# A change to a kernel

A Trainium2 kernel in raw Bass. Each change is traced through the code before it is run; then its result is given, and at the end why.

## The inputs

From the reference program:

~~~python
D_MODEL = 2048
BATCH = 1
SEQ = 256
DEPTH = 2
DEC_BATCH = 8
DEC_SEQ = 1
PAST_LEN = 2048
PAGE_SIZE = 128
MIX_WIDTH = D_MODEL
N_MEM = 256
MEM_HEADS = 4
MEM_HEAD_DIM = 128
MEM_WIDTH = MEM_HEADS * MEM_HEAD_DIM
TOK_WIDTH = MIX_WIDTH - MEM_WIDTH
FOX_HEAD_DIM = 128
FOX_HEADS = TOK_WIDTH // FOX_HEAD_DIM
RWKV_HEAD_DIM = 64
RWKV_HEADS = TOK_WIDTH // RWKV_HEAD_DIM
DECAY_LORA = 96
ICLR_LORA = 96
SHIFT_DIM = 3 * TOK_WIDTH + DECAY_LORA + ICLR_LORA
FOX_IN = 3 * TOK_WIDTH + FOX_HEADS + MEM_WIDTH + MIX_WIDTH
RWKV_IN = SHIFT_DIM + MEM_WIDTH + MIX_WIDTH
FOX_SPLITS = (TOK_WIDTH, 2 * TOK_WIDTH, 3 * TOK_WIDTH, 3 * TOK_WIDTH + FOX_HEADS, 3 * TOK_WIDTH + FOX_HEADS + MEM_WIDTH)
RWKV_SPLITS = (SHIFT_DIM, SHIFT_DIM + MEM_WIDTH)
SHIFT_SPLITS = (TOK_WIDTH, 2 * TOK_WIDTH, 3 * TOK_WIDTH, 3 * TOK_WIDTH + DECAY_LORA)
N_FOX_LAYERS = (DEPTH + 1) // 2
N_RWKV_LAYERS = DEPTH // 2
Q_BLOCK = 128
RMS_EPS = 1e-6
GN_EPS = 64e-5
NEG_INF = -1e30
~~~

The reference program's inputs, by name, type and shape:

~~~text
x_prompt: float32 [1, 256, 2048]
x_sample: float32 [8, 1, 2048]
cache_fox_k: float32 [1, 160, 128, 12, 128]
cache_fox_v: float32 [1, 160, 128, 12, 128]
cache_fox_logf: float32 [1, 160, 128, 12]
cache_mem_k: float32 [2, 8, 256, 4, 128]
cache_mem_v: float32 [2, 8, 256, 4, 128]
state_rwkv_wkv: float32 [1, 8, 24, 64, 64]
state_rwkv_shift: float32 [1, 8, 1, 4800]
page_table: int32 [8, 16]
mem_prompt: float32 [1, 256, 2048]
g_pre: float32 [2, 2048]
g_post: float32 [2, 2048]
g_mem: float32 [2, 2048]
w_mem: float32 [2, 2048, 1024]
w_o: float32 [2, 2048, 2048]
fox_w_in: float32 [1, 2048, 7180]
fox_b_f: float32 [1, 12]
rwkv_w_in: float32 [1, 2048, 7360]
rwkv_mu: float32 [1, 4800]
rwkv_w0: float32 [1, 1536]
rwkv_w_w2: float32 [1, 96, 1536]
rwkv_a0: float32 [1, 1536]
rwkv_w_a2: float32 [1, 96, 1536]
rwkv_k_k: float32 [1, 1536]
rwkv_k_a: float32 [1, 1536]
rwkv_r_k: float32 [1, 1536]
rwkv_ln_w: float32 [1, 1536]
rwkv_ln_b: float32 [1, 1536]
~~~

## The kernel

This version passes the check below. Parts that the changes do not touch are left out, as marked.

~~~python
from contextlib import ExitStack
import numpy as np
import concourse.bass as bass
from concourse import mybir
F32 = mybir.dt.float32
I32 = mybir.dt.int32
ALU = mybir.AluOpType
ACT = mybir.ActivationFunctionType
AX = mybir.AxisListType
P = 128
D = 2048
KT = D // P
NPR = 256
NS = 8
T = NPR + NS
NT = NPR // P
FH = 12
# ... lines 18 to 22 left out
LORA = 96
SHT = 38
U = 256
# ... lines 26 to 33 left out
AR = 11930
SCALE = 128.0 ** -0.5
EXPM = float(np.exp(-0.5))
RMS_EPS = 1e-6
# ... lines 38 to 40 left out
C_ID, C_ONE, C_BO, C_TRI, C_CAUS = 0, 128, 384, 512, 640
C_I64 = 768
C_REV = C_I64 + 64
C_N = C_REV + 128
# ... lines 45 to 70 left out
UNITS = [("wq", n, "q", 2 * n) for n in range(6)] + [("wqm0", n, "qm", 2 * n) for n in range(2)]
# ... lines 72 to 76 left out
    for name, unit, kind in (("wkv", 2 * n, "k"), ("wkv", 2 * n + 1, "v")):
# ... lines 78 to 100 left out
M_WO0 = 2 * len(UNITS)
UNITS += [("wo0", n, "wo", 2 * n) for n in range(8)]
M_OF = {(u[2], u[3] + t): 2 * n + t for n, u in enumerate(UNITS) for t in range(2)}
M_LORA, M_QM1, M_RKV, M_G1, M_WO1 = 88, 90, 94, 130, 146
U_LORA, U_QM1, U_G1, U_WO1 = 44, 46, 48, 56
# ... lines 106 to 108 left out
STREAMS = (0, 1, 2, 3, MS, 4, 5, 6, 7)
# ... lines 110 to 122 left out
CST = [sum(NCH[:n]) for n in range(N_STREAMS + 1)]
# ... lines 124 to 126 left out
        at_ = KST[n_ - 1] + 4 + 2 * c_ if c_ < 3 else KST[n_] + c_ - 3
        SPREAD_AT.setdefault(at_, []).append((n_, c_))
# ... lines 129 to 135 stand in the diff
for n_ in range(N_STREAMS):
    V_COPIES.append(c_)
# ... lines 138 to 151 left out
def trunk_step(nc, I, O):
    ctx = ExitStack()
    with ctx:
        def sb(name, shape, dt=F32):
            return ctx.enter_context(nc.sbuf_tensor(name, shape, dt))
        sems = {}
        def sem(name):
            if name not in sems:
                sems[name] = ctx.enter_context(nc.semaphore(name))
            return sems[name]
        xT = sb("xT", [P, KT, T])
        qT = xT
        hT = sb("hT", [P, KT, T])
        oT = sb("oT", [P, KT, T])
        gT = sb("gT", [P, KT, T])
        wring = sb("wring", [P, 2, KT * U])
        kvr = sb("kvr", [P, 2 * (RUNIT + VUNIT)])
        cst = sb("cst", [P, C_N])
# ... lines 170 to 178 left out
        arena = sb("arena", [P, AR])
        class Region:
            def __init__(self, ap, size):
                self.ap, self.size, self.at = ap, size, 0
            def take(self, *shape, parts=P):
                n = int(np.prod(shape))
                a = self.ap[0:parts, self.at:self.at + n]
                self.at += n
                assert self.at <= self.size, (self.at, self.size)
                if len(shape) == 1:
                    return a
                names = "abcd"[:len(shape)]
                return a.rearrange(f"p ({' '.join(names)}) -> p {' '.join(names)}",
                                   **{x: s for x, s in zip(names, shape)})
        psum = ctx.enter_context(nc.psum_tensor("psum", [P, 8, 512], F32))
        A, B, Wp, Y = (psum[:, n, :] for n in (2, 3, 4, 7))
# ... lines 195 to 203 left out
        ones = cst[:, C_ONE:C_ONE + P]
# ... lines 205 to 212 left out
        r0 = Region(arena, AR)
        DS = r0.take(NS * PAGES * FH)
        qb = r0.take(2, FH * P)
# ... lines 216 to 221 stand in the diff
        ov = r0.take(4 * P)
        dm = r0.take(2, NPR, parts=FH)
        dT = r0.take(NPR, parts=FH)
        fpT = r0.take(T, parts=FH)
        ftmp = r0.take(T, parts=FH)
        frow = r0.take(NT, FH)
        rs = r0.take(T)
# ... lines 229 to 234 left out
        m12 = r0.take(1)
        dg = r0.take(32)
        ps = r0.take(32)
        rdenM = r0.take(NS, MH)
        o1M = r0.take(NS, MH)
# ... lines 240 to 251 stand in the diff
        qT1 = r1.take(MH, T)
        wlT = r1.take(2, T)
# ... lines 254 to 256 left out
        sx = r1.take(3, T)
# ... lines 258 to 279 left out
        shout = r1.take(SHT, 1 + NS)
        S1, Ps1, mx1, dg1, ps1, mb1, rden1 = (r1.take(8) for _ in range(7))
# ... lines 282 to 287 stand in the diff
        Pp1 = rg.take(2, NPR)
        PT1 = rg.take(2, NPR)
        rg1 = Region(gflat, KT * T)
# ... lines 291 to 298 left out
        yT = rg1.take(T)
# ... lines 300 to 308 left out
        gpre = lambda l: gvec[:, 0, l, :]
        gpost = lambda l: gvec[:, 1, l, :]
# ... lines 311 to 317 left out
            def do(self, ins):
                self.n += 1
                ins.then_inc(self.s, 1)
                self.eng.wait_ge(self.s, val(self.i, self.per, self.n))
# ... lines 322 to 327 left out
        near = nc.dram_tensor("near", (4, 8, BLK * BLK), F32, kind="Internal").ap()
        solvedU = nc.dram_tensor("solved_u", (4, 8, BLK * BLK), F32, kind="Internal").ap()
        solvedT = nc.dram_tensor("solved_t", (4, 8, BLK * BLK), F32, kind="Internal").ap()
# ... lines 331 to 337 stand in the diff
                dst = wring[:, slot, :]
                if isinstance(index, int):
# ... lines 340 to 343 left out
            def units(arr, count, m0):
                with sp.Fori(0, count // 2) as i:
                    for j in range(2):
                        index = sp.snap(i * 2 + j)
                        sp.wait_ge(sem("p_done"), val(i, 4, m0 + 2 * j - 2))
                        unit(arr, index, j)
            for u, (name, index, kind, first) in enumerate(UNITS):
                if u >= 2:
                    sp.wait_ge(sem("p_done"), 2 * u - 2)
                unit(I[name], index, u % 2, "w0_full")
                if u == 1:
                    sp.dma_start(gflat[:, 0:KT * NMEM], I["memT"].rearrange("p k t -> p (k t)")).then_inc(sem("mem_in"), 16)
                    sp.dma_start(bf[:, :], I["bf"]).then_inc(sem("vec_in2"), 16)
                    sp.dma_start(muL[:, :], I["muL"]).then_inc(sem("vec_in2"), 16)
                    sp.dma_start(lnv[:, :, :].rearrange("p a b -> p (a b)"), I["lnv"]).then_inc(sem("vec_in2"), 16)
                    sp.dma_start(shL[:, :, :], I["shL"]).then_inc(sem("vec_in2"), 16)
                if (kind, first) == ("k", 0):
                    sp.wait_ge(sem("p_done"), M_OF["m0", 7] + 1)
                    sp.dma_start(gflat[:, 0:KT * NMEM], I["memT"].rearrange("p k t -> p (k t)")).then_inc(sem("mem_in2"), 16)
                if (kind, first) == ("wo", 2):
# ... lines 364 to 366 left out
                    sp.dma_start(xT[:, :, :], I["xT"]).then_inc(sem("x_in2"), 16)
            sp.wait_ge(sem("p_done"), M_LORA - 2)
            unit(I["wl"], 0, 0)
            sp.wait_ge(sem("p_done"), M_LORA)
            unit(I["wl"], 1, 1)
            sp.wait_ge(sem("p_done"), M_LORA + 1)
            unit(I["wqm1"], 0, 0)
            sp.wait_ge(sem("p_done"), M_LORA + 2)
# ... lines 375 to 383 left out
            sp.wait_ge(sem("p_done"), M_QM1 + 4)
# ... lines 385 to 405 left out
                    sp.wait_ge(sem("p_done"), M_RKV + 3 * (o + 2))
# ... lines 407 to 412 left out
        def _(pool):
# ... lines 414 to 458 left out
        def _(pe):
            mm = nc.tensor.matmul
            def tile(m, rhs, n):
                u, t, slot = m // 2, m % 2, m // 2 % 2
                if t == 0:
                    pe.wait_ge(sem(f"w0_full{slot}"), 16 * (u // 2 + 1))
                w = wring[:, slot, :].rearrange("p (k n) -> p k n", k=KT)
                pe.wait_ge(sem("p_free"), m + 1)
# ... lines 467 to 472 stand in the diff
                    w = wring[:, j, 0:KT * tiles * width].rearrange("p (k n) -> p k n", k=KT)
                    for t in range(tiles):
                        m = m0 + j * tiles + t
                        pe.wait_ge(sem("p_free"), val(i, 2 * tiles, m + 1))
                        for k in range(KT):
                            last = mm(psum[0:width, m % 2, 0:n], w[:, k, t * width:(t + 1) * width], rhs[:, k, 0:n],
                                      start=(k == 0), stop=(k == KT - 1))
                        last.then_inc(sem("p_done"), 1)
            def sum_squares(o, buf, n):
                for k in range(KT):
                    if k % 4 == 0:
                        pe.wait_ge(sem("n_sq"), 4 * o + k // 4 + 1)
                    last = mm(A[:, 0:n], ones, buf[:, k, 0:n], start=(k == 0), stop=(k == KT - 1))
                last.then_inc(sem("n_ss"), 1)
# ... lines 487 to 508 left out
            def weigh(o, values, causal, PTw):
# ... lines 510 to 514 left out
                mm(Y[:, q0:NPR], values[:, 0, :], PTw[:, 0, q0:NPR], start=True, stop=False)
                mm(Y[:, q0:NPR], values[:, 1, :], PTw[:, 1, q0:NPR], start=False, stop=True).then_inc(sem("at_y"), 1)
            def forget(n):
                if n == 0:
# ... lines 519 to 535 stand in the diff
                for t in range(NT):
                    last = nc.tensor.transpose(B[:, t * P:(t + 1) * P], mvT[:, h, t * P:(t + 1) * P], ident)
                last.then_inc(sem("mr_t"), 1)
            def value_rows(n):
                pe.wait_ge(sem("p_free"), M_OF["v", 2 * n + 1] + 1 + 2)
                pe.wait_ge(sem(B_FREE["vr", n][0]), B_FREE["vr", n][1])
# ... lines 542 to 546 left out
            def self_scores():
# ... lines 548 to 550 left out
                mm(Y[:, FH * NS:2 * FH * NS], cst[0:FH, C_ONE:C_ONE + P], fd.rearrange("p h s -> p (h s)"),
                   start=True, stop=True).then_inc(sem("self_y"), 1)
            def step(name, *at):
                if name == "unit":
                    _, _, kind, first = UNITS[at[0]]
# ... lines 556 to 562 stand in the diff
                elif name == "f":
                    forget(at[0])
                elif name == "mr":
                    memory_rows(*at)
                elif name == "vr":
                    value_rows(at[0])
                elif name == "self":
                    self_scores()
                elif name == "S":
                    h = at[0] - MH
                    if h < 0:
                        if at[0] == 0:
                            pe.wait_ge(sem("p_free"), M_OF["m0", 3] + 1 + 2)
                            pe.wait_ge(sem("lf_d"), 3)
                        scores(at[0], kmT[:, at[0], :], qT[:, FH + at[0], 0:NPR], False)
                    else:
                        pe.wait_ge(sem("p_free"), M_OF["k", h // 2 * 2 + 1] + 1 + 2)
                        scores(at[0], kvp[:, h % 2, 0:NPR], qT[:, h, 0:NPR], True)
                elif name == "T":
                    pe.wait_ge(sem(B_FREE["T", at[0]][0]), B_FREE["T", at[0]][1])
                    turn_weights(at[0], at[0] >= MH, Pp)
# ... lines 584 to 590 stand in the diff
                        pe.wait_ge(sem("vr_out"), (at[0] - MH) // 2 + 1)
                        weigh(at[0], vrow[:, at[0] % 2, :, :], True, PT)
            def spread_queries(n, c):
                x, nth = STREAMS[n], CST[n] + c
                pe.wait_ge(sem("qb_c"), nth)
                if nth == 0:
                    pe.wait_ge(sem("lf_d"), 3)
                if x == MS and c == 0:
                    pe.wait_ge(sem("p_free"), M_OF["qm", 3] + 1 + 2)
# ... lines 600 to 603 left out
            def largest(n):
# ... lines 605 to 607 left out
                nc.tensor.transpose(A[0:nh, 0:P], mx[:, 0:nh], ident).then_inc(sem("sm_mt"), 1)
            def spread_largest(n):
                nh = 32 if STREAMS[n] == MS else FH
                pe.wait_ge(sem("sm_dg"), n + 1)
                mm(A[:, 256:256 + nh], cst[0:nh, C_ONE:C_ONE + P], dg[0:nh, 0:nh], start=True, stop=True).then_inc(sem("sm_mb"), 1)
            def denominators(n):
                nh = 32 if STREAMS[n] == MS else FH
                pe.wait_ge(sem("sm_ps"), n + 1)
                mm(A[:, 256:256 + nh], ones, ps[:, 0:nh], start=True, stop=True).then_inc(sem("sm_den"), 1)
# ... lines 617 to 645 left out
            def memory_samples():
                with pe.Fori(0, NS // 2) as i:
                    for j in range(2):
                        pe.wait_ge(sem("ms_qd"), val(i, 2, j + 1))
                        mm(Wp, ones, qd1, start=True, stop=True).then_inc(sem("ms_qb"), 1)
                        pe.wait_ge(sem("ms_mx"), val(i, 2, j + 1))
                        nc.tensor.transpose(B[0:MH, 0:P], mx1[:, 0:MH], ident).then_inc(sem("ms_mt"), 1)
# ... lines 653 to 656 left out
                        mm(A[:, 256:256 + MH], ones, ps1[:, 0:MH], start=True, stop=True).then_inc(sem("ms_den"), 1)
                        pe.wait_ge(sem(f"v_full{j}"), val(i, 16, 16 * (NK // VRING + 1)))
                        for g in range(2):
                            for h in range(MH):
                                last = mm(Y[:, h:h + 1], vring[:, j, g * 512 + h * P:g * 512 + (h + 1) * P],
                                          Ps1[:, g * MH + h:g * MH + h + 1],
                                          start=(g == 0 and h == 0), stop=(g == 1), skip_group_check=True)
# ... lines 664 to 672 stand in the diff
                    pe.wait_ge(sem("pt_in"), 48)
                    for h in range(FH):
                        last = mm((Wp, Xp, Vp)[h // 4][:, h % 4 * P:(h % 4 + 1) * P], LF[:, h:PAGE_W:FH], cst[:, C_REV:C_REV + P],
                                  start=True, stop=True)
                    last.then_inc(sem("lf_t"), 1)
                if u == 4:
                    pe.wait_ge(sem("lf_fs"), 1)
                    for c in range(3):
                        out, cols = (Wp, Xp, Vp)[c], slice(c * 512, (c + 1) * 512)
                        mm(out, cst[:, C_TRI:C_TRI + P], lfT[:, cols], start=True, stop=False)
                        mm(out, ones, Fs[:, cols], start=False, stop=True).then_inc(sem("d_t"), 1)
            pe.wait_ge(sem("p_free"), M_OF["q", 11] + 1 + 2)
            for c in range(FH // 4):
                spread_queries(0, c)
            for slot in range(SLOTS):
# ... lines 688 to 699 left out
                for x in SLOT_STEPS[slot]:
                    step(*x)
                for x in SPREAD_AT.get(slot, ()):
                    spread_queries(*x)
            turn_outputs(*V_ENDS[SLOTS])
# ... lines 705 to 714 stand in the diff
                o = MH + FH + h
                if h == 0:
# ... lines 717 to 721 left out
            def turn_of(o):
# ... lines 723 to 725 left out
                def project_part(n):
# ... lines 727 to 731 left out
                    if n % 4 == 0:
                        pe.wait_ge(sem("p_free"), m + 1)
# ... lines 734 to 736 left out
                    if n % 4 == 3:
                        last.then_inc(sem("p_done"), 1)
# ... lines 739 to 796 left out
                def level_d(n):
# ... lines 798 to 802 left out
                    for q in range(4):
                        x, at0, W = X[:, q // 2, :], (q % 2) * 256, Wsb[:, q * P:(q + 1) * P]
                        if n == 0:
                            U = TU16[:, q, P:2 * P]
# ... lines 807 to 908 left out
            with pe.Fori(0, 4) as i:
                project(i, U_G1, M_G1, hT, T)
# ... lines 911 to 917 stand in the diff
            act.dma_start(wfb, I["wf"]).then_inc(sem("wf_in"), 16)
            act.sem_inc(sem("p_free"), 2)
            def tile_out(i, per, m, dst, n, func=ACT.Copy, scale=1.0, width=P, then=None):
                act.wait_ge(sem("p_done"), val(i, per, m + 1))
                ac(dst, psum[0:width, m % 2, 0:n], func, scale=scale).then_inc(sem("p_free"), 1)
            def dyn(buf, i, k):
                return buf[:, bass.ds(i + k, 1), :].rearrange("p a t -> p (a t)")
# ... lines 925 to 930 stand in the diff
                    act.wait_ge(sem("stored_mem"), 32)
                    act.wait_ge(sem("mr_t"), MH)
                act.wait_ge(sem("p_done"), m + 1)
                ac(kmT[:, n, :] if n < MH else mvT[:, n - MH, :], psum[:, m % 2, 0:NMEM], ACT.Copy).then_inc(sem("p_free"), 1)
                if n == 2 * MH - 1:
                    act.wait_ge(sem("p_free"), m + 1 + 2)
                    act.dma_start(O["mk"][layer], kmT[:, :, :].rearrange("p h t -> p (h t)")).then_inc(sem("stored_mem"), 16)
                    act.dma_start(O["mv"][layer], mvT.rearrange("p h t -> p (h t)")).then_inc(sem("stored_mem"), 16)
            def kv_tile(kind, m, n):
# ... lines 940 to 945 left out
                act.wait_ge(sem("p_done"), m + 1)
                ac(kvp[:, b, :], psum[:, m % 2, 0:T], ACT.Copy)
                ac((kS, vS)[kind == "v"][:, n, :], psum[:, m % 2, NPR:T], ACT.Copy).then_inc(sem("p_free"), 1)
                if j == 1:
                    act.wait_ge(sem("p_free"), m + 1 + 2)
# ... lines 951 to 959 left out
            def turned(o, causal, PTw):
                act.wait_ge(sem("at_t"), o + 1)
                act.wait_ge(sem("at_y"), o)
                if causal:
                    ac(PTw[:, 0, :], B[:, 0:NPR], ACT.Copy)
                    ac(PTw[:, 1, P:NPR], B[:, NPR + P:2 * NPR], ACT.Copy).then_inc(sem("at_pt"), 1)
                else:
                    ac(PTw[:, :, :].rearrange("p a t -> p (a t)"), B[:, :], ACT.Copy).then_inc(sem("at_pt"), 1)
            def weighed(o, dst):
                act.wait_ge(sem("at_y"), o + 1)
                ac(dst, Y[:, 0:NPR], ACT.Copy).then_inc(sem("at_o"), 1)
            def step(name, *at):
                if name == "unit":
                    _, _, kind, first = UNITS[at[0]]
                    for t in range(2):
                        m, n = 2 * at[0] + t, first + t
                        if kind in ("m0", "m1"):
                            memory_tile(int(kind[1]), m, n)
                        elif kind in ("k", "v"):
                            kv_tile(kind, m, n)
                        elif kind == "g":
                            if n == 0:
                                act.wait_ge(sem("p_done"), M_MEM1 + 1)
                            tile_out(None, 1, m, gT[:, n, :], T, func=ACT.Silu)
# ... lines 984 to 1001 stand in the diff
                    if layer:
                        act.wait_ge(sem("at_y"), MH)
                    ac(vmr[:, :, h, :], B[:, 0:NPR].rearrange("p (t n) -> p t n", t=NT), ACT.Copy).then_inc(sem("mr_out"), 1)
                elif name == "vr":
                    act.wait_ge(sem("vr_t"), at[0] + 1)
                    act.wait_ge(sem("at_y"), MH + 2 * at[0] if at[0] else 0)
                    ac(vrow, B.rearrange("p (h t n) -> p h t n", h=2, t=NT), ACT.Copy).then_inc(sem("vr_out"), 1)
                elif name == "S":
                    exponents(at[0], at[0] >= MH, Pp, nm, rsum)
                elif name == "T":
                    turned(at[0], at[0] >= MH, PT)
                elif name == "O":
                    weighed(at[0], oT[:, at[0] - MH if at[0] >= MH else FH + at[0], 0:NPR])
            def queries_out(n, c):
                x, nth = STREAMS[n], CST[n] + c
                act.wait_ge(sem("qb_t"), nth + 1)
# ... lines 1018 to 1023 left out
                ac(qb[:, n % 2, c % 3 * 512:(c % 3 + 1) * 512], Wp, ACT.Copy).then_inc(sem("qb_c"), 1)
            def keys_exponents(n):
# ... lines 1026 to 1028 left out
                if STREAMS[n] == MS:
                    ac(PM[:, 0:64], SM.rearrange("p t c -> p (t c)"), ACT.Exp).then_inc(sem("sm_e"), 1)
# ... lines 1031 to 1056 left out
            for u in range(6):
# ... lines 1058 to 1060 left out
                if u == 2:
                    act.wait_ge(sem("lf_t"), 1)
                    act.wait_ge(sem("n_ss"), 2)
# ... lines 1064 to 1066 left out
                if u == 4:
                    for c in range(3):
                        act.wait_ge(sem("d_t"), c + 1)
                        ac(DS.rearrange("p (n h) -> p h n", h=FH)[:, 4 * c:4 * c + 4, :],
                           (Wp, Xp, Vp)[c].rearrange("p (h n) -> p h n", h=4), ACT.Copy).then_inc(sem("lf_d"), 1)
            for c in range(FH // 4):
                queries_out(0, c)
            nth = 0
            for slot in range(SLOTS + 1):
# ... lines 1076 to 1086 left out
                for x in SPREAD_AT.get(slot, ()):
                    queries_out(*x)
            act.wait_ge(sem("mg_in"), 1)
            ac(e1, e1, ACT.Exp)
# ... lines 1091 to 1101 stand in the diff
            act.wait_ge(sem("lr_s"), 1)
            ac(wlT[0:LORA, 0, :], sx[0:LORA, 0, :], ACT.Tanh)
            ac(wlT[0:LORA, 1, :], sx[0:LORA, 1, :], ACT.Copy).then_inc(sem("lr_out"), 1)
# ... lines 1105 to 1112 left out
            def turn_of(o):
# ... lines 1114 to 1121 left out
                def projected(t):
# ... lines 1123 to 1129 left out
                    act.wait_ge(sem("p_done"), m + 1)
                    ac(pb[:, t, 1:T + 1], psum[:, m % 2, 0:T], ACT.Copy)
                    ac(shout[:, 3 * (o + 2) + t, :], psum[:, m % 2, NPR - 1:T], ACT.Copy)
                    ac(pm[:, t, :], psum[:, m % 2, 0:T], ACT.Copy, scale=om[:, b, t:t + 1]).then_inc(sem("p_free"), 1)
# ... lines 1134 to 1172 left out
                if prepare:
# ... lines 1174 to 1178 left out
                    ac(lw[:, NPR:T], lw[:, NPR:T], ACT.Exp, scale=-EXPM).then_inc(sem("ex_out"), 1)
# ... lines 1180 to 1194 left out
                if prepare:
                    act.wait_ge(sem("ss_out"), o + 2)
                    act.dma_start(O["ws"][o + 1], s0[:, a, :]).then_inc(sem(f"pair_stored{a}"), 16)
                if solve:
                    act.wait_ge(sem("st_out"), o + 1)
                    act.dma_start(O["wp"][o], ST).then_inc(sem("pair_stored_p"), 16)
# ... lines 1201 to 1203 left out
            act.dma_start(O["sh"], shout[:, :, :].rearrange("p a b -> p (a b)")).then_inc(sem("stored_sh"), 16)
            act.wait_ge(sem("pair_done"), RP)
            with act.Fori(0, 4) as i:
# ... lines 1207 to 1219 stand in the diff
                act.wait_ge(sem(f"pair_stored{j}"), 16 * RP // 2)
            act.wait_ge(sem("pair_stored_p"), 16 * RP)
        @block.vector
        def _(dve):
            v_ = nc.vector
            tt, ts, stt = v_.tensor_tensor, v_.tensor_scalar, v_.scalar_tensor_tensor
# ... lines 1226 to 1231 stand in the diff
                dve.wait_ge(sem("n_ss"), o + 1)
                ts(buf[:, 0:n], A[:, 0:n], 1.0 / D, RMS_EPS, ALU.mult, ALU.add).then_inc(sem("n_ms"), 1)
                dve.wait_ge(sem("n_rt"), o + 1)
                ch.do(v_.reciprocal(buf[:, 0:n], buf[:, 0:n]))
            def scaled_rows(dst, src, n, g, buf):
# ... lines 1237 to 1242 stand in the diff
                for t in range(NT):
                    nk = P * (t + 1) if causal else NMEM
                    last = v_.tensor_reduce(nm_[:, t:t + 1], Xp[:, t * NPR:t * NPR + nk], AX.X, ALU.max, negate=True)
                last.then_inc(sem("at_m"), 1)
            def weights(o, causal, Pw, rsum_, rinv_):
                dve.wait_ge(sem("at_e"), o + 1)
                ch.do(v_.reciprocal(rinv_, rsum_))
                for t in range(NT):
                    nk = P * (t + 1) if causal else NMEM
                    last = ts(Pw[:, t, 0:nk], Pw[:, t, 0:nk], rinv_[:, t:t + 1], None, ALU.mult)
                last.then_inc(sem("at_p"), 1)
            def decays_of(o):
# ... lines 1255 to 1261 stand in the diff
                ts(dm[:, 1, :], dT, sel, -1.0, ALU.mult, ALU.mult).then_inc(sem("at_in"), 1)
# ... lines 1263 to 1278 stand in the diff
                    weights(at[0], at[0] >= MH, Pp, rsum, rinv)
                    if at[0] >= MH:
                        decays_of(at[0] + 1)
                elif name == "dm":
                    decays_of(at[0])
                elif name == "mn":
                    dve.wait_ge(sem("mem_in2"), 16)
# ... lines 1286 to 1292 stand in the diff
                    dve.wait_ge(sem("self_y"), 1)
                    v_.tensor_copy(selfS.rearrange("p h s -> p (h s)"), Y[:, 0:FH * NS])
                    v_.tensor_copy(fS.rearrange("p h s -> p (h s)"), Y[:, FH * NS:2 * FH * NS]).then_inc(sem("self_out"), 1)
                elif name == "gp":
                    c = at[0]
                    dve.wait_ge(sem("p_free"), M_OF["g", 4 * c + 3] + 1 + 2)
                    dve.wait_ge(sem("at_o"), MH + FH)
                    tt(gT[:, 4 * c:4 * c + 4, 0:NPR], oT[:, 4 * c:4 * c + 4, 0:NPR], gT[:, 4 * c:4 * c + 4, 0:NPR],
                       ALU.mult).then_inc(sem("gp_out"), 1)
# ... lines 1302 to 1377 left out
            def memory_samples():
                with dve.Fori(0, NS // 2) as i:
                    ch.enter(i, 2 * 3)
                    for j in range(2):
                        s = i * 2 + (NPR + j)
                        q = qT1[:, :, bass.ds(s, 1)]
                        tt(qd1.rearrange("p (h n) -> p h n", h=MH), ident.unsqueeze(1).to_broadcast([P, MH, P]),
                           q.to_broadcast([P, MH, P]), ALU.mult).then_inc(sem("ms_qd"), 1)
# ... lines 1386 to 1397 left out
                        ts(dg1[0:MH, 0:MH], ident[0:MH, 0:MH], m121[0:MH, 0:1], None, ALU.mult).then_inc(sem("ms_dg"), 1)
# ... lines 1399 to 1401 left out
                        tt(s3, s3, mb1[:, 0:MH].unsqueeze(1).to_broadcast([P, 2, MH]), ALU.subtract).then_inc(sem("ms_sub"), 1)
                        dve.wait_ge(sem("ms_e"), val(i, 2, j + 1))
                        v_.tensor_reduce(ps1[:, 0:MH], Ps1.rearrange("p (g h) -> p h g", h=MH), AX.X, ALU.add).then_inc(sem("ms_ps"), 1)
# ... lines 1405 to 1410 left out
            def gated(n, samples):
                dve.wait_ge(sem("ms_free"), samples + 2)
                dve.wait_ge(sem("p_free"), n)
# ... lines 1414 to 1438 stand in the diff
            v_.memset(Ps[:, :, PAGES * FH:], 0.0)
            ch.do(v_.memset(starts, 1.0))
            ch.do(v_.memset(starts.rearrange("p (n g) -> p n g", g=PAGES)[:, :, 0:1], 0.0))
            inverse_root(1, NMEM, rsm)
# ... lines 1443 to 1445 left out
            tt(Fs, Fs, lfT, ALU.subtract).then_inc(sem("lf_fs"), 1)
            for slot in range(SLOTS):
# ... lines 1448 to 1460 left out
                for x in SLOT_STEPS[slot]:
                    step(*x)
            merge()
# ... lines 1464 to 1473 stand in the diff
                p_ = p_[0:rows_, :]
                cur = p_[:, 1:T + 1]
                tt(df[0:rows_, 0:NPR], p_[:, 0:NPR], cur[:, 0:NPR], ALU.subtract)
                ch.do(tt(df[0:rows_, NPR:T], prev, cur[:, NPR:T], ALU.subtract))
                ch.do(stt(sx[0:rows_, x, :], df[0:rows_, :], mu, cur, ALU.mult, ALU.add))
                return v_.tensor_copy(dst, p_[:, NPR:T + 1])
            dve.wait_ge(sem("p_free"), M_LORA + 2 + 2)
# ... lines 1481 to 1485 left out
            dve.wait_ge(sem("p_free"), M_QM1 + 4 + 2)
# ... lines 1487 to 1491 left out
            def turn_of(o):
# ... lines 1493 to 1513 left out
                    dve.wait_ge(sem("p_free"), M_RKV + 3 * (o + 1) + 3 + 2)
# ... lines 1515 to 1610 left out
                if solve:
                    dve.wait_ge(sem("y_y"), 2 * o + 1)
                    stt(S0p, Xp[:, 256:256 + P], sc4[:, b, 1:2], blockones, ALU.mult, ALU.mult).then_inc(sem("st_in"), 1)
                if prepare:
                    dve.wait_ge(sem("z_y"), 3 * (o + 1) + 1)
                    ch.do(tt(zt, x3(A), bs(bb), ALU.mult))
                    dve.sem_inc(sem("z_used"), 1)
# ... lines 1618 to 1620 left out
                    dve.sem_inc(sem("z_used"), 1)
                    tt(s3, s3, zt, ALU.add).then_inc(sem("ss_out"), 1)
# ... lines 1623 to 1627 left out
                    v_.tensor_reduce(ys[:, a, :], x3(Z[:, 1, :]), AX.X, ALU.add).then_inc(sem("prepared"), 1)
                if solve:
# ... lines 1630 to 1632 left out
                    v_.tensor_copy(yT[:, NPR:T], ys[:, b, :]).then_inc(sem("gn_in"), 1)
                    dve.wait_ge(sem("pair_stored_p"), 16 * o)
                    dve.wait_ge(sem("st_in"), o + 1)
                    ch.do(tt(ST, S0p, Xp[:, 256 + P:512], ALU.add))
                    stt(ST, ST, sc4[:, b, 3:4], blockones, ALU.mult, ALU.mult).then_inc(sem("st_out"), 1)
            dve.wait_ge(sem("masks_in"), 16)
# ... lines 1639 to 1645 stand in the diff
    import concourse.bacc as bacc
    from concourse.bass_utils import run_bass_kernel_spmd as run
    x = {k: np.asarray(v) for k, v in inputs.items()}
    def tiles(a):
# ... lines 1650 to 1657 left out
    A_["xT"] = tiles(np.concatenate([x["x_prompt"][0], x["x_sample"][:, 0]], 0).T)
# ... lines 1659 to 1666 left out
    at = 3 * tw + FH
# ... lines 1668 to 1673 left out
    at = 3 * tw + 2 * LORA
# ... lines 1675 to 1701 left out
    arrays, I, O = {}, {}, {}
    for n, a in A_.items():
        a = np.ascontiguousarray(a)
        arrays["in_" + n] = a
        I[n] = nc.dram_tensor("in_" + n, a.shape, mybir.dt.from_np(a.dtype), kind="ExternalInput").ap()
    for n, shape in _OUTS.items():
        O[n] = nc.dram_tensor("out_" + n, shape, F32, kind="ExternalOutput").ap()
# ... lines 1709 to 1726 left out
~~~

## The check

Each version is built for the chip and then run in the instruction-level simulator with its race detector on. The run must end, and the outputs must be finite and agree with the reference within bounds. A version can fail by a data race, a semaphore race, a deadlock, NaN or inf, wrong values, a read of memory that it has not written, or a refusal by the build. The simulator fills memory that was never written with NaN and refuses most reads of bytes that still belong to an earlier tile.

## Change 1, to the kernel above

~~~diff
--- before.py
+++ after.py
@@ -129,7 +129,7 @@
 B_FREE, b_ = {}, None
 for x_ in STEPS0:
     after_ = {"mr": lambda l, h: ("mr_out", l * MH + h + 1), "T": lambda o: ("at_pt", o + 1),
-              "vr": lambda n: ("vr_out", n + 1), "f": lambda n: ("f_row", 1) if n == 1 else None}.get(x_[0])
+              "vr": lambda n: ("vr_out", n + 1), "f": lambda n: ("f_act", 3) if n == 1 else None}.get(x_[0])
     if after_ and after_(*x_[1:]):
         B_FREE[x_], b_ = b_, after_(*x_[1:])
 V_ENDS, V_COPIES, c_ = {}, [], 0
@@ -216,6 +216,7 @@
         S = r0.take(2, PAGES * FH)
         Ps = r0.take(2, PAGES * FH + 24)
         kvp = r0.take(4, T)
+        evict_at = r0.at
         vrow = r0.take(2, NT, P)
         Pp = r0.take(2, NPR)
         PT = r0.take(2, NPR)
@@ -240,12 +241,17 @@
         nm = r0.take(2)
         rsum = r0.take(2)
         rinv = r0.take(2)
+        gsq = r0.take(KT)
         prod = mvT[:, 0, 0:FH * NS].rearrange("p (h s) -> p h s", h=FH)
         fd = ftmp[:, 0:FH * NS].rearrange("p (h s) -> p h s", h=FH)
         fS = mvT[:, 1, 0:FH * NS].rearrange("p (h s) -> p h s", h=FH)
         LF = DS
         lfT, Fs = oflat[:, 0:PAGE_W], oflat[:, PAGE_W:2 * PAGE_W]
         starts = qb[:, 1, :]
+        re = Region(arena[:, evict_at:evict_at + 4 * 512], 4 * 512)
+        sq0 = re.take(2, T)
+        acc0, accg, accx, prx, inv2 = (re.take(T) for _ in range(5))
+        inss, rsx = rs, sq0[:, 0, :]
         rm = Region(qb[:, 1, :], PAGE_W)
         mf, mall, e1, e2, den, num = (rm.take(FH, NS) for _ in range(6))
         r1 = Region(arena, AR)
@@ -282,6 +288,7 @@
         m121 = r1.take(1)
         nm1, rsum1, rinv1 = (r1.take(2) for _ in range(3))
         rs1 = r1.take(T)
+        sq1, acc1 = sx[:, 0:2, :], sx[:, 2, :]
         rg = Region(gflat, KT * T)
         qd1 = rg.take(MH * P)
         qb1 = rg.take(MH * P)
@@ -331,7 +338,8 @@
         block = ctx.enter_context(nc.Block())
         @block.sync
         def _(sp):
-            sp.dma_start(xT[:, :, :], I["xT"]).then_inc(sem("x_in"), 16)
+            for c in range(4):
+                sp.dma_start(xT[:, 4 * c:4 * c + 4, :], I["xT"][:, 4 * c:4 * c + 4, :]).then_inc(sem(f"x_quarter{c}"), 16)
             sp.dma_start(cst[:, :], I["consts"]).then_inc(sem("const_in"), 16)
             sp.dma_start(gvec[:, :, :, :].rearrange("p a l k -> p (a l k)"), I["gvec"]).then_inc(sem("vec_in"), 16)
             def unit(arr, index, slot, full="w_full"):
@@ -467,6 +475,30 @@
                 for k in range(KT):
                     last = mm(psum[:, m % 2, 0:n], w[:, k, t * P:(t + 1) * P], rhs[:, k, 0:n], start=(k == 0), stop=(k == KT - 1))
                 last.then_inc(sem("p_done"), 1)
+            def norm_tile(m, after, n):
+                u, t, slot = m // 2, m % 2, m // 2 % 2
+                if t == 0:
+                    pe.wait_ge(sem(f"w0_full{slot}"), 16 * (u // 2 + 1))
+                w = wring[:, slot, :].rearrange("p (k n) -> p k n", k=KT)
+                pe.wait_ge(sem("p_free"), m + 1)
+                for k in range(KT):
+                    if k % 4 == 0:
+                        pe.wait_ge(sem("h_out"), after + k // 4 + 1)
+                    last = mm(psum[:, m % 2, 0:n], w[:, k, t * P:(t + 1) * P], hT[:, k, 0:n], start=(k == 0), stop=(k == KT - 1))
+                last.then_inc(sem("p_done"), 1)
+            def lora_tiles(after):
+                for t in range(2):
+                    pe.wait_ge(sem(f"w_full{t}"), 16)
+                    pe.wait_ge(sem("p_free"), M_LORA + t + 1)
+                for k in range(KT):
+                    if k % 4 == 0:
+                        pe.wait_ge(sem("h_out"), after + k // 4 + 1)
+                    for t in range(2):
+                        m = M_LORA + t
+                        w = wring[:, t, 0:KT * LORA].rearrange("p (k n) -> p k n", k=KT)
+                        last = mm(psum[0:LORA, m % 2, 0:T], w[:, k, :], hT[:, k, :], start=(k == 0), stop=(k == KT - 1))
+                        if k == KT - 1:
+                            last.then_inc(sem("p_done"), 1)
             def project(i, base_u, m0, rhs, n, width=P, tiles=2, srcs=None):
                 for j in range(2):
                     pe.wait_ge(sem(f"w_full{j}"), val(i, 16, 16 * ((base_u - U_LORA) // 2 + 1)))
@@ -519,17 +551,17 @@
                     pe.wait_ge(sem("wf_in"), 16)
                     for k in range(KT):
                         last = mm(Y[0:FH, 0:T], wfb[:, k, :], hT[:, k, :], start=(k == 0), stop=(k == KT - 1))
-                    last.then_inc(sem("f_y"), 1)
+                    last.then_inc(sem("f_mm"), 1)
                 elif n == 1:
-                    pe.wait_ge(sem("f_out"), 1)
+                    pe.wait_ge(sem("f_vec"), 2)
                     for t in range(NT):
                         last = nc.tensor.transpose(B[:, t * FH:(t + 1) * FH], fpT[:, t * P:(t + 1) * P], ident[0:FH, 0:FH])
-                    last.then_inc(sem("f_t"), 1)
+                    last.then_inc(sem("f_mm"), 1)
                 else:
-                    pe.wait_ge(sem("f_row"), 1)
+                    pe.wait_ge(sem("f_act"), 3)
                     mm(Y[0:FH, 0:P], frow[:, 0, :], cst[:, C_TRI:C_TRI + P], start=True, stop=False)
                     mm(Y[0:FH, 0:P], frow[:, 1, :], ones, start=False, stop=True)
-                    mm(Y[0:FH, P:2 * P], frow[:, 1, :], cst[:, C_TRI:C_TRI + P], start=True, stop=True).then_inc(sem("d_y"), 1)
+                    mm(Y[0:FH, P:2 * P], frow[:, 1, :], cst[:, C_TRI:C_TRI + P], start=True, stop=True).then_inc(sem("f_mm"), 1)
             def memory_rows(layer, h):
                 pe.wait_ge(sem("p_free"), M_OF[f"m{layer}", MH + h] + 1 + 2)
                 pe.wait_ge(sem(B_FREE["mr", layer, h][0]), B_FREE["mr", layer, h][1])
@@ -556,7 +588,7 @@
                     for t in range(2):
                         if kind in ("m0", "m1"):
                             if t == 0:
-                                pe.wait_ge(sem("n_out"), 2 if kind == "m0" else 3)
+                                pe.wait_ge(sem("n_out"), 1 if kind == "m0" else 2)
                             tile(2 * at[0] + t, memv, NMEM)
                         else:
                             tile(2 * at[0] + t, hT, T)
@@ -584,7 +616,7 @@
                 elif name == "O":
                     if at[0] < MH:
                         if at[0] == 0:
-                            pe.wait_ge(sem("d_out"), 1)
+                            pe.wait_ge(sem("f_act"), 4)
                             pe.wait_ge(sem("mr_out"), MH)
                         weigh(at[0], vmr[:, :, at[0], :], False, PT)
                     else:
@@ -664,9 +696,12 @@
                         last.then_inc(sem("ms_pv"), 1)
             pe.wait_ge(sem("const_in"), 16)
             sum_squares(0, hT, T)
-            pe.wait_ge(sem("n_out"), 1)
             for u in range(6):
-                step("unit", u)
+                if u == 0:
+                    norm_tile(0, 0, T)
+                    tile(1, hT, T)
+                else:
+                    step("unit", u)
                 if u == 1:
                     sum_squares(1, oT, NMEM)
                 if u == 2:
@@ -705,10 +740,10 @@
             pe.wait_ge(sem("u_out"), 1)
             for m in range(M_WO0, M_WO0 + 16):
                 tile(m, gT, T)
-            sum_squares(2, hT, T)
-            sum_squares(3, hT, T)
-            pe.wait_ge(sem("n_out"), 5)
-            project(None, U_LORA, M_LORA, hT, T, width=LORA, tiles=1)
+            for n, (out, total) in enumerate(((A, acc0), (B, accg), (Wp, accx))):
+                pe.wait_ge(sem("n_acc"), n + 1)
+                mm(out[:, 0:T], ones, total, start=True, stop=True).then_inc(sem("n_ss"), 1)
+            lora_tiles(4)
             project(None, U_QM1, M_QM1, hT, T)
             pe.wait_ge(sem("p_free"), M_QM1 + 4 + 2)
             for h in range(MH):
@@ -911,7 +946,8 @@
             pe.wait_ge(sem("u_out"), 2)
             with pe.Fori(0, 4) as i:
                 project(i, U_WO1, M_WO1, gT, T)
-            sum_squares(4, hT, T)
+            pe.wait_ge(sem("n_acc"), 4)
+            mm(A[:, 0:T], ones, acc1, start=True, stop=True).then_inc(sem("n_ss"), 1)
         @block.scalar
         def _(act):
             ac = nc.scalar.activation
@@ -925,6 +961,13 @@
             def root(o, buf):
                 act.wait_ge(sem("n_ms"), o + 1)
                 ac(buf, buf, ACT.Sqrt).then_inc(sem("n_rt"), 1)
+            def output_tile(layer, m, n):
+                sq, nth = (sq0, sq1)[layer], 16 * layer + n
+                act.wait_ge(sem("p_done"), m + 1)
+                ac(oT[:, n, :], psum[:, m % 2, 0:T], ACT.Copy, scale=gpost(layer)[:, n:n + 1])
+                if n >= 2:
+                    act.wait_ge(sem("sq_used"), nth - 1)
+                ac(sq[:, n % 2, :], psum[:, m % 2, 0:T], ACT.Square).then_inc(sem("p_free"), 1)
             def memory_tile(layer, m, n):
                 if layer and n == 0:
                     act.wait_ge(sem("at_s"), MH)
@@ -984,18 +1027,18 @@
                         else:
                             tile_out(None, 1, m, qT[:, n if kind == "q" else FH + n, :], T, scale=SCALE)
                 elif name == "f" and at[0] == 0:
-                    act.wait_ge(sem("f_abs"), 1)
-                    ac(ftmp, ftmp, ACT.Exp, scale=-1.0).then_inc(sem("f_e"), 1)
-                    act.wait_ge(sem("f_e"), 1)
-                    ac(ftmp, ftmp, ACT.Ln, bias=1.0).then_inc(sem("f_ln"), 1)
-                    act.wait_ge(sem("f_out"), 1)
+                    act.wait_ge(sem("f_vec"), 1)
+                    ac(ftmp, ftmp, ACT.Exp, scale=-1.0).then_inc(sem("f_act"), 1)
+                    act.wait_ge(sem("f_act"), 1)
+                    ac(ftmp, ftmp, ACT.Ln, bias=1.0).then_inc(sem("f_act"), 1)
+                    act.wait_ge(sem("f_vec"), 2)
                     act.dma_start(O["lf"], fpT).then_inc(sem("stored_lf"), 16)
                 elif name == "f" and at[0] == 1:
-                    act.wait_ge(sem("f_t"), 1)
-                    ac(frow.rearrange("p t h -> p (t h)"), B[:, 0:NT * FH], ACT.Copy).then_inc(sem("f_row"), 1)
+                    act.wait_ge(sem("f_mm"), 2)
+                    ac(frow.rearrange("p t h -> p (t h)"), B[:, 0:NT * FH], ACT.Copy).then_inc(sem("f_act"), 1)
                 elif name == "f":
-                    act.wait_ge(sem("d_y"), 1)
-                    ac(dT, Y[0:FH, 0:NPR], ACT.Copy).then_inc(sem("d_out"), 1)
+                    act.wait_ge(sem("f_mm"), 3)
+                    ac(dT, Y[0:FH, 0:NPR], ACT.Copy).then_inc(sem("f_act"), 1)
                 elif name == "mr":
                     layer, h = at
                     act.wait_ge(sem("mr_t"), layer * MH + h + 1)
@@ -1091,11 +1134,13 @@
             ac(e2, e2, ACT.Exp).then_inc(sem("mg_e"), 1)
             act.wait_ge(sem("u_out"), 1)
             for n in range(16):
-                tile_out(None, 1, M_WO0 + n, oT[:, n, :], T)
-            root(2, rs)
+                output_tile(0, M_WO0 + n, n)
+            act.wait_ge(sem("n_ms"), 3)
+            ac(rsx, inv2, ACT.Sqrt).then_inc(sem("n_rt"), 1)
+            act.wait_ge(sem("n_ms"), 4)
+            ac(inv2, inv2, ACT.Sqrt).then_inc(sem("n_rt"), 1)
             act.wait_ge(sem("stored_kv"), 32 * FH // 2)
             act.wait_ge(sem("stored_mem"), 64)
-            root(3, rs)
             act.wait_ge(sem("lr_free"), 1)
             for t in range(2):
                 tile_out(None, 2, M_LORA + t, pb[0:LORA, t, 1:T + 1], T, width=LORA)
@@ -1207,13 +1252,14 @@
                 for t in range(4):
                     tile_out(i, 4, M_G1 + t, dyn(gT, i * 4, t), T, func=ACT.Silu)
             act.wait_ge(sem("u_out"), 2)
-            with act.Fori(0, 4) as i:
-                for t in range(4):
-                    tile_out(i, 4, M_WO1 + t, dyn(oT, i * 4, t), T)
+            for n in range(16):
+                output_tile(1, M_WO1 + n, n)
             root(4, rs1)
-            act.wait_ge(sem("x_out"), 2)
-            act.dma_start(O["yT"], xT[:, :, :].rearrange("p k t -> p (k t)")).then_inc(sem("stored_y"), 16)
-            act.wait_ge(sem("stored_y"), 16)
+            for c in range(4):
+                act.wait_ge(sem("x_out"), c + 1)
+                act.dma_start(O["yT"][:, 4 * c * T:(4 * c + 4) * T], xT[:, 4 * c:4 * c + 4, :].rearrange("p k t -> p (k t)"))\
+                    .then_inc(sem("stored_y"), 16)
+            act.wait_ge(sem("stored_y"), 64)
             act.wait_ge(sem("stored_lf"), 16)
             act.wait_ge(sem("stored_sh"), 16)
             for j in range(2):
@@ -1226,6 +1272,8 @@
             ch = Chain(dve, "dve_step")
             def squares(o, dst, src, n):
                 for c in range(4):
+                    if o == 0:
+                        dve.wait_ge(sem(f"x_quarter{c}"), 16)
                     tt(dst[:, 4 * c:4 * c + 4, 0:n], src[:, 4 * c:4 * c + 4, 0:n], src[:, 4 * c:4 * c + 4, 0:n],
                        ALU.mult).then_inc(sem("n_sq"), 1)
             def inverse_root(o, n, buf):
@@ -1237,6 +1285,10 @@
                 for k in range(KT):
                     last = stt(dst[:, k, 0:n], src[:, k, 0:n], g[:, k:k + 1], buf[:, 0:n], ALU.mult, ALU.mult)
                 last.then_inc(sem("n_out"), 1)
+            def input_rows(c, g, buf):
+                for k in range(4 * c, 4 * c + 4):
+                    last = stt(hT[:, k, :], xT[:, k, :], g[:, k:k + 1], buf, ALU.mult, ALU.mult)
+                last.then_inc(sem("h_out"), 1)
             def largest_score(o, causal, nm_):
                 dve.wait_ge(sem("at_s"), o + 1)
                 dve.wait_ge(sem("at_e"), o)
@@ -1255,7 +1307,7 @@
                 h = o - MH
                 if h >= FH:
                     return
-                dve.wait_ge(sem("d_out"), 1)
+                dve.wait_ge(sem("f_act"), 4)
                 dve.wait_ge(sem("at_s"), o if h else 0)
                 sel = ident[0:FH, h:h + 1]
                 ts(dm[:, 0, :], dT, sel, None, ALU.mult)
@@ -1263,16 +1315,16 @@
             def step(name, *at):
                 if name == "f" and at[0] == 0:
                     dve.wait_ge(sem("vec_in2"), 64)
-                    dve.wait_ge(sem("f_y"), 1)
+                    dve.wait_ge(sem("f_mm"), 1)
                     ch.do(ts(fpT, Y[0:FH, 0:T], bf[:, 0:1], None, ALU.add))
                     ch.do(ts(ftmp, fpT, -1.0, None, ALU.mult))
-                    tt(ftmp, ftmp, fpT, ALU.max).then_inc(sem("f_abs"), 1)
+                    tt(ftmp, ftmp, fpT, ALU.max).then_inc(sem("f_vec"), 1)
                     ch.do(ts(fpT, fpT, 0.0, None, ALU.min))
-                    dve.wait_ge(sem("f_ln"), 1)
-                    tt(fpT, fpT, ftmp, ALU.subtract).then_inc(sem("f_out"), 1)
-                    dve.wait_ge(sem("f_out"), 1)
+                    dve.wait_ge(sem("f_act"), 2)
+                    tt(fpT, fpT, ftmp, ALU.subtract).then_inc(sem("f_vec"), 1)
+                    dve.wait_ge(sem("f_vec"), 2)
                     tt(fd, ident[0:FH, 0:FH].unsqueeze(2).to_broadcast([FH, FH, NS]),
-                       fpT[:, NPR:T].unsqueeze(1).to_broadcast([FH, FH, NS]), ALU.mult).then_inc(sem("fd_out"), 1)
+                       fpT[:, NPR:T].unsqueeze(1).to_broadcast([FH, FH, NS]), ALU.mult).then_inc(sem("f_vec"), 1)
                 elif name == "S":
                     largest_score(at[0], at[0] >= MH, nm)
                 elif name == "T":
@@ -1286,7 +1338,7 @@
                     scaled_rows(memv, memv, NMEM, gmem(1), rsm)
                 elif name == "self":
                     dve.wait_ge(sem("p_free"), M_OF["v", FH - 1] + 1 + 2)
-                    dve.wait_ge(sem("fd_out"), 1)
+                    dve.wait_ge(sem("f_vec"), 3)
                     dve.wait_ge(sem("mr_t"), 2 * MH)
                     dve.wait_ge(sem("stored_mem"), 64)
                     tt(prod, qT[:, 0:FH, NPR:T], kS, ALU.mult).then_inc(sem("self_p"), 1)
@@ -1414,25 +1466,43 @@
                 for c in range(4):
                     last = tt(gT[:, 4 * c:4 * c + 4, :], oT[:, 4 * c:4 * c + 4, :], gT[:, 4 * c:4 * c + 4, :], ALU.mult)
                 last.then_inc(sem("u_out"), 1)
-            def residual(o, n, layer, buf):
-                dve.wait_ge(sem("p_free"), n)
-                squares(o, hT, oT, T)
-                inverse_root(o, T, buf)
-                g = gpost(layer)
-                for k in range(KT):
-                    last = stt(oT[:, k, :], oT[:, k, :], g[:, k:k + 1], buf, ALU.mult, ALU.mult)
-                ch.do(last)
-                for c in range(4):
-                    last = tt(xT[:, 4 * c:4 * c + 4, :], xT[:, 4 * c:4 * c + 4, :], oT[:, 4 * c:4 * c + 4, :], ALU.add)
-                ch.do(last)
-                dve.sem_inc(sem("n_out"), 1)
-                dve.sem_inc(sem("x_out"), 1)
+            def output_sums(layer, n):
+                nth = 16 * layer + n
+                dve.wait_ge(sem("p_free"), (M_WO0, M_WO1)[layer] + n + 1 + 2)
+                s, total = (sq0, sq1)[layer][:, n % 2, :], (acc0, acc1)[layer]
+                last = v_.tensor_copy(total, s) if n == 0 else tt(total, total, s, ALU.add)
+                if layer:
+                    last.then_inc(sem("sq_used"), 1)
+                    dve.wait_ge(sem("sq_used"), nth + 1)
+                    return
+                if n == 15:
+                    last.then_inc(sem("n_acc"), 1)
+                g = gsq[:, n:n + 1]
+                last = ts(accg, s, g, None, ALU.mult) if n == 0 else stt(accg, s, g, accg, ALU.mult, ALU.add)
+                last.then_inc(sem("sq_used"), 1)
+                dve.wait_ge(sem("sq_used"), nth + 1)
+                if n == 15:
+                    dve.sem_inc(sem("n_acc"), 1)
+                if n == 0:
+                    ch.do(tt(accx, xT[:, n, :], oT[:, n, :], ALU.mult))
+                else:
+                    ch.do(tt(prx, xT[:, n, :], oT[:, n, :], ALU.mult))
+                    last = tt(accx, accx, prx, ALU.add)
+                    if n == 15:
+                        last.then_inc(sem("n_acc"), 1)
+            def residual(c, buf):
+                rows4 = slice(4 * c, 4 * c + 4)
+                ch.do(tt(oT[:, rows4, :], oT[:, rows4, :], buf.unsqueeze(1).to_broadcast([P, 4, T]), ALU.mult))
+                return tt(xT[:, rows4, :], xT[:, rows4, :], oT[:, rows4, :], ALU.add)
             dve.sem_inc(sem("ms_free"), 2)
-            dve.wait_ge(sem("x_in"), 16)
             squares(0, hT, xT, T)
             inverse_root(0, T, rs)
             dve.wait_ge(sem("vec_in"), 16)
-            scaled_rows(hT, xT, T, gpre(0), rs)
+            for c in range(4):
+                input_rows(c, gpre(0), rs)
+            dve.wait_ge(sem("h_out"), 4)
+            v_.tensor_copy(inss, A[:, 0:T])
+            tt(gsq, gpost(0), gpost(0), ALU.mult)
             dve.wait_ge(sem("mem_in"), 16)
             squares(1, oT, memv, NMEM)
             v_.memset(PM[:, 64:96], 0.0)
@@ -1464,10 +1534,26 @@
             dve.wait_ge(sem("gp_out"), 4)
             tt(gT[:, :, NPR:T], oT[:, :, NPR:T], gT[:, :, NPR:T], ALU.mult).then_inc(sem("u_out"), 1)
             dve.wait_ge(sem("x_in2"), 16)
-            residual(2, M_WO0 + 16 + 2, 0, rs)
-            squares(3, hT, xT, T)
-            inverse_root(3, T, rs)
-            scaled_rows(hT, xT, T, gpre(1), rs)
+            for n in range(16):
+                output_sums(0, n)
+            dve.wait_ge(sem("n_ss"), 3)
+            ch.do(ts(inv2, A[:, 0:T], 1.0 / D, RMS_EPS, ALU.mult, ALU.add))
+            v_.reciprocal(inv2, inv2).then_inc(sem("n_ms"), 1)
+            dve.wait_ge(sem("n_ms"), 3)
+            dve.wait_ge(sem("n_ss"), 5)
+            ch.do(tt(prx, inv2, B[:, 0:T], ALU.mult))
+            ch.do(tt(prx, prx, inss, ALU.add))
+            dve.wait_ge(sem("n_rt"), 3)
+            ch.do(tt(accx, rsx, Wp[:, 0:T], ALU.mult))
+            ch.do(stt(prx, accx, 2.0, prx, ALU.mult, ALU.add))
+            ch.do(ts(prx, prx, 0.0, 1.0 / D, ALU.max, ALU.mult))
+            ch.do(ts(inv2, prx, RMS_EPS, None, ALU.add))
+            v_.reciprocal(inv2, inv2).then_inc(sem("n_ms"), 1)
+            for c in range(4):
+                ch.do(residual(c, rsx))
+                if c == 0:
+                    dve.wait_ge(sem("n_rt"), 4)
+                input_rows(c, gpre(1), inv2)
             ch.do(v_.memset(pb[:, :, 0:1], 0.0))
             dve.sem_inc(sem("lr_free"), 1)
             def shift(x, rows_, p_, prev, mu, dst):
@@ -1639,7 +1725,15 @@
             for o in range(-1, RP + 1):
                 turn_of(o)
             gated(M_G1 + 16 + 2, NS)
-            residual(4, M_WO1 + 16 + 2, 1, rs1)
+            for n in range(16):
+                output_sums(1, n)
+            dve.sem_inc(sem("n_acc"), 1)
+            dve.wait_ge(sem("n_ss"), 6)
+            ts(rs1, A[:, 0:T], 1.0 / D, RMS_EPS, ALU.mult, ALU.add).then_inc(sem("n_ms"), 1)
+            dve.wait_ge(sem("n_rt"), 5)
+            ch.do(v_.reciprocal(rs1, rs1))
+            for c in range(4):
+                residual(c, rs1).then_inc(sem("x_out"), 1)
 _OUTS = {"yT": (P, KT * T), "mk": (2, P, MH * NMEM), "mv": (2, P, MH * NMEM), "fk": (P, FH * T), "fv": (P, FH * T),
          "lf": (FH, T), "sh": (P, SHT * 9), "wp": (RP, P, P), "ws": (RP, P, NS * 64)}
 def kernel(**inputs):
~~~

### Trace

1. The hunks in order.
 - `B_FREE`: "f" now names `("f_act", 3)`.
 - Arena: `evict_at`, `gsq`, and region `re` (`sq0`, `acc0`, `accg`, `accx`, `prx`, `inv2`); `inss` aliases `rs`, `rsx` aliases `sq0[:, 0, :]`.
 - r1: `sq1`, `acc1` alias `sx`.
 - SP: `xT` loads in four DMAs on `x_quarter0..3`.
 - PE: `norm_tile`, `lora_tiles`; forget semaphores merge into `f_mm`, `f_vec`, `f_act`; `n_out` counts drop by one; three one-shot sums go into A, B, Wp (banks 2, 3, 4); last sum goes into A.
 - ACT: `output_tile` (scaled copy plus square), two Sqrts, `yT` stored in quarters.
 - DVE: `input_rows`, `output_sums`, a new `residual`, and norm algebra from sums.

2. Forget semaphores. `f_vec` rises on DVE only: abs 1, `fpT` 2, `fd` 3. `f_act` rises on ACT only: Exp 1, Ln 2, `frow` 3, `dT` 4. `f_mm` rises on PE only: 1, 2, 3. Could a wait be met by the wrong increment? DVE waits `f_act` 2 for Ln; PE waits `f_vec` 2 for `fpT`, `f_act` 3 for `frow` and 4 for `dT`; "self" waits `f_vec` 3. Each sequence is a dependency chain, so the counts arrive in that order. `B_FREE` 3 is the `frow` copy that reads B. Counts agree.

3. Input. `squares` with o = 0 waits `x_quarter{c}` 16 before slice 4c..4c+3, and each DMA has its own semaphore, as the Trainium skill's DMA page requires for transfers in flight. PE reads `hT` under `n_sq`, and DVE overwrites it in `input_rows` only after `n_ss` 1 inside `inverse_root`. `norm_tile(0, 0, T)` waits `h_out` 1, 2, 3, 4 at k = 0, 4, 8, 12; `tile(1, hT)` follows. Does ACT overwrite `xT` (it is `qT`) too soon? Its first write needs `p_done` 1, which needs `h_out` 4, after every `xT` read.

4. `tensor_copy(inss, A[:, 0:T])`. `rs` is still read by `input_rows`, but `dve.wait_ge(sem("h_out"), 4)` stands first. A is next written by `sum_squares(1, ...)`, which waits `n_sq` 5; that increment belongs to a later DVE op than the copy, on a strict FIFO queue. No bank conflict.

5. `n_out`: only two `scaled_rows` remain, giving 1 for "m0" and 2 for "m1", as waited. `n_ss`: 2 from sum_squares, 5 after the three sums, 6 at the end. `n_ms`: 1, 2, then 3, 4, and 5 for `root(4, rs1)`. `n_rt` follows as 3, 4, 5. All waits match.

6. Region `re`: 2·264 + 5·264 = 1848 of 2048. The bytes under it are `vrow`, `Pp`, `PT`, `ov`, 512 each. Is something still reading them? ACT's first `sq0` write needs `p_done` 73 (`M_WO0` + 1 with `M_WO0` = 72, since `M_LORA` is 88). PE issues that tile after `u_out` 1, which DVE gives after `merge()`; PE's `turn_outputs` also comes before the tile. DVE's first write waits `p_free` 75. Closed. The hidden loads into r1 buffers cannot be judged here.

7. `output_tile`, layer 0. n = 0 writes slot 0, n = 1 slot 1; n = 2 waits `sq_used` 1, given by `accg` of n = 0, the second reader of that slot. n = 15 waits 14, given by n = 13. Layer 1: n = 2, nth = 18, waits 17, given at nth 16. `p_free` comes from the Square, the second ACT op, so both the `oT` copy and psum read are finished. Is `gpost` loaded for ACT? DVE waits `vec_in` 16 before anything leading to `u_out`, so it is ordered.

8. `output_sums(0, n)`. DVE waits `p_free` 72 + n + 3, which with two initial increments means tile n is out. Same-engine reads: the Trainium skill's Vector page says the DRAIN does not make read-after-write safe. `acc0` at n is followed by `accg` and a wait on its increment, so `acc0` and `accg` are complete before trip n + 1. `accx` is added after that wait without its own; the next trip's `sq_used` wait follows a later DVE op, so `accx` is complete before it is read. `prx` goes through `ch.do`. At n = 0 all three are initialised by copy, `ts` and `tt`, so no unwritten byte is read. `gsq` was written long before.

9. `n_acc`: at n = 15 `acc0` gives 1, the `sem_inc` after the `sq_used` 16 wait gives 2 (`accg` complete), the `accx` add gives 3. PE waits 1, 2, 3 in order. Layer 1 gives 4 after `sq_used` 32. An early match is not possible.

10. Algebra. x' = x + r·g·o, with `oT` = g·o. Sum x'² = `inss` + 2r·sum(x·g·o) + r²·sum(g²o²). First `inv2` = 1/(mean + eps) = r², `rsx` = r. `prx` = r²·B + `inss`; `accx` = r·Wp; `prx` = 2·`accx` + `prx`; divide by D, add eps, reciprocal, Sqrt. Right. Is `inv2` rewritten while ACT reads it? `n_rt` 3 is waited before that `ts`. Is `accx` rewritten under PE? `n_ss` 5 is waited. Each DVE op has at most one PSUM tensor input.

11. Layer 1 input. `ch.do(residual(c, rsx))` then `input_rows(c, gpre(1), inv2)` after `n_rt` 4; `h_out` goes 5..8. `lora_tiles(4)` waits 5, 6, 7, 8. Its two accumulations sit in banks 0 and 1, so one start flag cannot clear the other's bits, as the Trainium skill's PSUM page has it per bank. `p_free` 89 and 90 are met by 2 + 88. SP loads wl on `p_done` 86 and 88, both before `lora_tiles`; `p_done` 89 releases slot 0 after its last read. No cycle: sums, then h, then lora.

12. ACT writes `pb` after `lr_free`, behind all `re` reads on DVE. A, B, Wp are read before `h_out` 5, and PE reuses them only after `lora_tiles`.

13. End. `sx` serves as `sq1`/`acc1` after `u_out` 2, behind the recurrent work. `rs1` is chained through `n_ms` 5, `n_rt` 5, `ch.do`. Each `x_out` c + 1 releases exactly quarter c; `stored_y` is waited to 64 = 4·16.

14. Other waiters on `x_in`, `x_out` 1 or `n_out` 4 could only be in omitted lines; none is printed. `gsq` grows r0 by 16 words under an unchanged `AR`, and that total cannot be formed. The riskiest new access is `sq0` reuse, closed by `act.wait_ge(sem("sq_used"), nth - 1)`. The forecast is that the version passes.

Verdict before the run: it passes the check (chance of passing: 83 in 100).

### Result

The version passed the check. It also gave the right result on a Trainium2 chip.

## Why change 1 passed

A near version failed with a data race:

~~~text
RaceCondition: Single-core race (core 0)
WRITE(arena) without proper synchronization with prior op READ(arena) which is DVE instruction #22, but this WRITE is only synchronized with DVE instructions through #6.
Prior Instruction I-11482 : DVE TensorScalarPtr out=[dt.float32@hT_set+3960:[[4224, 128], [1, 264]]] in=[dt.float32@xT_set+3960:[[4224, 128], [1, 264]], dt.float32@gvec_set+15:[[96, 128], [1, 1]], dt.float32@arena_set+9848:[[11930, 128], [1, 264]]] op0=AluOpType.mult reverse0=False op1=AluOpType.mult reverse1=False apply_transpose=False is_tensor_scalar_addr=False is_scalar_tensor_tensor=True is_tensor_tensor_scan=False negate_second_output=False  update:S[h_out]++1
[cut]
~~~

From that version to this one:

~~~diff
--- before.py
+++ after.py
@@ -340,5 +340,5 @@
         def _(sp):
             for c in range(4):
-                sp.dma_start(xT[:, 4 * c:4 * c + 4, :], I["xT"][:, 4 * c:4 * c + 4, :]).then_inc(sem(f"x_in{c}"), 16)
+                sp.dma_start(xT[:, 4 * c:4 * c + 4, :], I["xT"][:, 4 * c:4 * c + 4, :]).then_inc(sem(f"x_quarter{c}"), 16)
             sp.dma_start(cst[:, :], I["consts"]).then_inc(sem("const_in"), 16)
             sp.dma_start(gvec[:, :, :, :].rearrange("p a l k -> p (a l k)"), I["gvec"]).then_inc(sem("vec_in"), 16)
@@ -1274,5 +1274,5 @@
                 for c in range(4):
                     if o == 0:
-                        dve.wait_ge(sem(f"x_in{c}"), 16)
+                        dve.wait_ge(sem(f"x_quarter{c}"), 16)
                     tt(dst[:, 4 * c:4 * c + 4, 0:n], src[:, 4 * c:4 * c + 4, 0:n], src[:, 4 * c:4 * c + 4, 0:n],
                        ALU.mult).then_inc(sem("n_sq"), 1)
@@ -1501,4 +1501,5 @@
             for c in range(4):
                 input_rows(c, gpre(0), rs)
+            dve.wait_ge(sem("h_out"), 4)
             v_.tensor_copy(inss, A[:, 0:T])
             tt(gsq, gpost(0), gpost(0), ALU.mult)
~~~

The easiest place to break is the reuse of `rs`. `inss` is an alias of `rs`, and the sixteen `stt` operations of the four `input_rows(c, gpre(0), rs)` calls read `rs` just before `v_.tensor_copy(inss, A[:, 0:T])` overwrites it. `dve.wait_ge(sem("h_out"), 4)` stands between them, and the fourth increment comes from the last of those readers.

The near version lacked that wait. The other lines that differ rename `x_in{c}`, whose name at c = 2 was also the `x_in2` of the later reload of `xT`; the message does not report that sharing. The message names the reader: DVE instruction #22, with output at `hT_set+3960` (15 · 264, so k = 15) and input at `arena_set+9848`. On DVE, four squares, the `ts` and the reciprocal make #1 to #6, and sixteen `stt` make #7 to #22. The reciprocal is the last that `ch.do` waits for, which gives "only synchronized with DVE instructions through #6". The writer's id is cut. It is likely the `tensor_copy`, the next DVE instruction and a writer of `rs`.

The deciding rule is the message's: on DVE, a write such as this one after a read also needs a wait or an explicit drain. The Trainium skill's Vector page says that the DRAIN does not make a same-engine read-after-write safe; it measures no write-after-read. No chip run of the near version is shown.

The trace in hindsight. The forecast was right. Step 4 decided it: it saw that `rs` "is still read by `input_rows`" and closed it with the `h_out` 4 wait, the line the near version lacked. Recounted: 528 + 1320 = 1848 of 2048 words in `re`; `M_WO0` 72 gives `p_free` 75; `sq_used` ends at 32; `n_ss` at 6; `h_out` at 8. Step 14 ranked the `sq0` reuse as riskiest, while the run shows the `inss` copy broke first. Steps 6 and 14 left the r1 loads, the space total and the other waiters on old semaphores to omitted lines; the pass settles these for the simulator, and the right result on the chip agrees.

To carry over. When a change gives a buffer a second name and writes it under that name on the engine that has just read it, check that a wait that covers the last reader, or an explicit drain, stands before the write, since queue order alone was refused here.
